# A change to a kernel

A Trainium2 kernel in raw Bass. Each change is traced through the code before it is run; then its result is given, and at the end why.

## The inputs

From the reference program:

~~~python
D_MODEL = 1024
BATCH = 1
SEQ = 256
DEPTH = 2
D_MIX = D_MODEL
POOL_WIDTH = D_MIX // 4
POOL_WINDOWS = (2, 4, 8, 16)
POOL_GROUP_DIM = POOL_WIDTH // len(POOL_WINDOWS)
NSA_WIDTH = D_MIX - POOL_WIDTH
N_Q_HEADS = 8
HEAD_DIM = NSA_WIDTH // N_Q_HEADS
N_KV_GROUPS = 2
HEADS_PER_GROUP = N_Q_HEADS // N_KV_GROUPS
KV_WIDTH = N_KV_GROUPS * HEAD_DIM
N_BRANCHES = 3
CMP_STRIDE = 16
CMP_BLOCK = 2 * CMP_STRIDE
SLC_BLOCK = 64
N_SELECT = 16
WINDOW = 512
Q_BLOCK = 128
D_FF = 2816
D_IN = POOL_WIDTH + NSA_WIDTH + 6 * KV_WIDTH + N_BRANCHES * N_Q_HEADS
ALPHA = (2.0 * DEPTH) ** 0.25
BETA = (8.0 * DEPTH) ** -0.25
LN_EPS = 1e-5
NEG_BIG = -1e30
SEL_BIG = 1e30
GRID_W = 64
CTX_LEN = 256
HEAD_DIM_2 = 64
A_Q_HEADS = 8
A_KV_HEADS = 2
B_HEADS = 4
B_KEY_DIM = 128
B_VAL_DIM = 128
HGRN_CHUNK = 32
C_HEADS = 16
NA_ROWS = 8
NA_COLS = 16
CONV_W = 3
ROPE_THETA = 10000.0
EPS = 1e-6
ATTN_SCALE = HEAD_DIM_2 ** -0.5
HGRN_SCALE = B_KEY_DIM ** -0.5
N_EVEN = (DEPTH + 1) // 2
def setup_inputs(seed=0):
    out = dict(first_inputs(seed))
    for name, value in second_inputs(seed + 1).items():
        if name != "x":
            out[name + "_2"] = value
    return out
def setup_inputs(seed=0):
    import zlib
    import numpy as np
    out = dict(_drawn_inputs(seed))
    spreads = {}
    factors = {'pool_scale': 8.0,
     'cmp_pos_k': 57.01,
     'cmp_pos_v': 8.0,
     'even_q_norm_2': 6.966,
     'even_k_norm_2': 8.0,
     'odd_rpb_2': 8.0,
     'ffn_conv_b_2': 4.206}
    for name, (base, spread) in spreads.items():
        noise = np.random.default_rng([zlib.crc32(name.encode()), seed]).standard_normal(out[name].shape)
        drawn = base * np.exp(spread * noise) if base else spread * noise
        out[name] = jnp.asarray(drawn.astype(out[name].dtype))
    for name, factor in factors.items():
        out[name] = (out[name] * factor).astype(out[name].dtype)
    return out
~~~

## The kernel

This version passes the check below. Parts that the changes do not touch are left out, as marked.

~~~python
from contextlib import ExitStack, contextmanager
import numpy as np
import concourse.bass as bass
from concourse import mybir
class Buffers:
    pass
class Conv:
    def __init__(self, tap, bias):
        self.tap, self.bias = tap, bias
F32 = mybir.dt.float32
F32R = mybir.dt.float32r
ALU = mybir.AluOpType
# ... lines 13 to 15 left out
P = 128
D = 1024
FT = D // P
S = 256
# ... lines 20 to 31 left out
HD = 96
NH = 8
NG = 2
HPG = NH // NG
KVW = NG * HD
STRIDE = 16
CBLK = 32
NC = S // STRIDE - 1
# ... lines 40 to 63 left out
PAR_TILES = 7
# ... lines 65 to 152 left out
    def __init__(self, eng, sem, base=0):
        self.eng, self.sem, self.base, self.n = eng, sem, base, 0
# ... lines 155 to 159 left out
    for dst, src in ahead:
# ... lines 161 to 192 left out
def ln_scalar(act, k, s, t, par_g, par_b):
# ... lines 194 to 196 left out
    def second_half(tt):
        act.wait_ge(s["ln_shift"], tt + 1)
        act.activation(t.z[:, tt, BANK:D], k.ps[:, 2 * tt + 1, :], ACT.Identity, bias=t.shift[:, tt:tt + 1],
                       scale=t.rstd[:, tt:tt + 1]).then_inc(s["z1_ready"], 1)
# ... lines 201 to 206 left out
def turned(k, f, bank=4):
# ... lines 208 to 216 left out
def ln_buffers(nc, ctx):
    def sb(name, shape):
        return ctx.enter_context(nc.sbuf_tensor(f"{name}_{nc.next_id()}", shape, F32))
# ... lines 220 to 228 left out
def post_scalar(act, k, s, t, st=0):
    if st == 0:
        act.activation(t.shift[:, 0:1], k.eps[:, 1:2], ACT.Sqrt)
    for tt in range(TT):
        made, at = st * TT + tt + 1, 4 * st + 2 * tt
# ... lines 234 to 241 left out
def post_scale(dve, k, s, t, st=0):
    for tt in range(TT):
        made, at = st * TT + tt + 1, 4 * st + 2 * tt
# ... lines 245 to 268 left out
class Norm:
# ... lines 270 to 275 left out
    def scale(self, f, st):
# ... lines 277 to 304 left out
    def spread(self, pe, s):
# ... lines 306 to 339 left out
class Begin:
# ... lines 341 to 347 left out
    def __init__(self, nc, ctx, k, w):
        self.k, self.w = k, w
        self.rows = ctx.enter_context(nc.sbuf_tensor("par_rows", [P, PAR_TILES, P], F32))
# ... lines 351 to 360 left out
    def load_vectors(self, act, s):
        w, rows = self.w, self.rows
        act.wait_ge(s["rows_zeroed"], 1)
        act.activation(self.warm[96:P, :], rows[96:P, 2, 0:1], ACT.Copy)
        for name, tile, r in self.VECTORS:
            a = w[name]
            src = a.rearrange("(r p) -> r p", p=P) if len(a.shape) == 1 else a.rearrange("l (r p) -> (l r) p", p=P)
            act.dma_start(rows[r:r + src.shape[0], tile, :], src).then_inc(s["rows_in"], 16)
    def load_rest(self, sp, s):
        w, rows = self.w, self.rows
        for dst, src in self.consts:
# ... lines 372 to 392 left out
    def turn_x(self, pe, s):
# ... lines 394 to 396 left out
        for f in range(FT):
            for tt in range(TT):
                at = f % 2 * S + tt * P
# ... lines 400 to 408 left out
    def turn_rest(self, pe, s, step):
# ... lines 410 to 415 left out
        if step in (2, 3):
# ... lines 417 to 421 left out
            for i in range(FT // 2):
                f = (step - 2) * (FT // 2) + i
                for tt in range(TT):
                    at = i % 2 * S + tt * P
# ... lines 426 to 450 left out
def ffn_phase(nc, k, w_gate, w_up, w_down, src, ln=None, conv=None, post=None, mod=None, loaded=None, ahead=(), reloads=False, begin=None, norm=None):
# ... lines 452 to 460 left out
    with ExitStack() as ctx:
        def sb(name, shape, dt=F32):
            return ctx.enter_context(nc.sbuf_tensor(f"{name}_{nc.next_id()}", shape, dt))
# ... lines 464 to 485 left out
        with phase(nc, names) as (block, s):
# ... lines 487 to 620 left out
            def _(act):
# ... lines 622 to 630 left out
                def step(t, n, fixed):
# ... lines 632 to 641 left out
                    else:
                        for a in range(2):
                            act.wait_ge(s["c_ready"], t * 2 + (a + 1))
                            act.activation(cv[n][:, a, :], c[n][:, a, :], ACT.Identity, bias=conv.bias(t, a),
                                           scale=conv.tap(1, t, a)).then_inc(s["mid_ready"], 1)
# ... lines 647 to 697 left out
            def _(dve):
# ... lines 699 to 708 left out
                def step(t, n, fixed):
# ... lines 710 to 719 left out
                    if conv is not None:
# ... lines 721 to 725 left out
                        for a in range(2):
                            dve.wait_ge(s["mid_step"], t * 4 + (a + 1))
                            dve.scalar_tensor_tensor(cv[n][:, a, 0:S - 1], c[n][:, a, 1:S], conv.tap(2, t, a),
                                                     cv[n][:, a, 0:S - 1], ALU.mult, ALU.add).then_inc(s["mid_step"], 1)
# ... lines 730 to 741 left out
                    dve.tensor_tensor(h_lo[n][:, :], hid[n][:, :], h_hi[n][:, :].bitcast(F32), ALU.subtract).then_inc(s["h_ready"], 1)
# ... lines 743 to 758 left out
                for f in range(FT if not norm else 0):
                    if begin:
                        dve.wait_ge(s["x_used"], f // 2 + 1)
                    dve.tensor_copy(x_hi[:, f, :], src(f)).then_inc(s["x_hi"], 1)
# ... lines 763 to 778 left out
def ffn_both_phase(nc, k, b, w_gate, w_up, w_down, conv, gains, loaded, ahead, l):
# ... lines 780 to 786 left out
    T = S + CTX
    with ExitStack() as ctx:
        def sb(name, shape, dt=F32):
            return ctx.enter_context(nc.sbuf_tensor(f"{name}_{nc.next_id()}", shape, dt))
# ... lines 791 to 807 left out
        with phase(nc, names) as (block, s):
# ... lines 809 to 847 left out
            def _(pe):
# ... lines 849 to 855 left out
                def first_gate_up():
                    for f in range(FT):
                        pe.wait_ge(s["x_hi"], f + 1)
                        for n in range(2):
                            for a in range(2):
                                if f == 0:
                                    pe.wait_ge(s["w_hi"], 2 * n + a + 1)
# ... lines 863 to 925 left out
            def _(act):
                def hi_gu(t, n, a, fixed):
                    if a == 0:
                        act.wait_ge(gu_in[n], 16 * (fixed - n) + 32 if fixed is not None else (t - n) * 16 + 32)
                    act.activation(gu_hi[n][:, a, :, :], wgu[n][:, a, :, :], ACT.Copy).then_inc(s["w_hi"], 1)
                def hi_dn(t, n, fixed):
                    act.wait_ge(dn_in[n], 8 * (fixed - n) + 16 if fixed is not None else (t - n) * 8 + 16)
                    act.activation(dn_hi[n][:, :], wdn[n][:, :], ACT.Copy).then_inc(s["w_hi"], 1)
# ... lines 934 to 941 left out
                def step(t, n, fixed):
# ... lines 943 to 945 left out
                    for a in range(2):
                        act.activation(cv[n][:, a, :, :].rearrange("p s t -> p (s t)"), gu(n, a), ACT.Identity, bias=conv.bias(t, a),
                                       scale=conv.tap(1, t, a)).then_inc(s["mid_ready"], 1)
# ... lines 949 to 975 left out
            def _(dve):
                def lo_gu(n, a, made, first=False):
                    dve.wait_ge(s["w_hi"], made)
# ... lines 979 to 983 left out
                def lo_dn(n, made):
                    dve.wait_ge(s["w_hi"], made)
                    dve.tensor_tensor(dn_lo[n][:, :], wdn[n][:, :], dn_hi[n][:, :].bitcast(F32), ALU.subtract).then_inc(s["dn_split"], 1)
                def lo_pair(i):
# ... lines 988 to 992 left out
                    dve.tensor_tensor(ch_lo[n][:, :, :], ctx_hid[:, 2 * i:2 * i + 2, :], ch_hi[n][:, :, :].bitcast(F32),
                                      ALU.subtract).then_inc(s["pair_lo"], 1)
                def step(t, n, fixed):
# ... lines 996 to 999 left out
                    for a in range(2):
                        dve.scalar_tensor_tensor(cv[n][:, a, :, 1:S], streams(n, a)[:, :, 0:S - 1], conv.tap(0, t, a),
                                                 cv[n][:, a, :, 1:S], ALU.mult, ALU.add).then_inc(s["mid_step"], 1)
                    for a in range(2):
                        dve.wait_ge(s["mid_step"], t * 4 + (a + 1))
                        dve.scalar_tensor_tensor(cv[n][:, a, :, 0:S - 1], streams(n, a)[:, :, 1:S], conv.tap(2, t, a),
                                                 cv[n][:, a, :, 0:S - 1], ALU.mult, ALU.add).then_inc(s["mid_step"], 1)
# ... lines 1007 to 1015 left out
                    dve.tensor_tensor(h_lo[n][:, :], hid[n][:, :], h_hi[n][:, :].bitcast(F32), ALU.subtract).then_inc(s["h_ready"], 1)
# ... lines 1017 to 1037 left out
def out_phase(nc, k, chunks, ln=None, post=None, ahead=(), stream=None, raw=None):
    names = ["w0_in", "w1_in", "w2_in", "hi_made", "lo_made", "chunk_done", "ahead_in"] + (LN_SEMS if ln else POST_SEMS)
    LAST = len(chunks) - 1
    SLOTS = 3
    with ExitStack() as ctx:
        def sb(name, shape):
            return ctx.enter_context(nc.sbuf_tensor(f"{name}_{nc.next_id()}", shape, F32R))
        w_hi, w_lo = sb("out_w_hi", [P, SLOTS, D]), sb("out_w_lo", [P, SLOTS, D])
        y_hi, y_lo = sb("out_y_hi", [P, SLOTS, S]), sb("out_y_lo", [P, SLOTS, S])
        t = ln_buffers(nc, ctx)
        if stream is not None:
            chunks = [(y, raw[:, n % SLOTS, :]) for n, y in enumerate(chunks)]
        with phase(nc, names) as (block, s):
# ... lines 1051 to 1060 left out
            def _(pe):
# ... lines 1062 to 1066 left out
                for n, (y, _) in enumerate(chunks):
                    rows, m = y.shape[0], n % SLOTS
                    if n == 0:
                        for p, (a, b) in enumerate(((y_hi, w_hi), (y_hi, w_lo), (y_lo, w_hi))):
                            pe.wait_ge(s["lo_made"] if p else s["hi_made"], p or 2)
                            for tt in range(TT):
                                for c in range(2):
                                    last = pe.matmul(k.ps[:, 2 * tt + c, :], a[0:rows, m, tt * P:(tt + 1) * P], b[0:rows, m, c * BANK:(c + 1) * BANK],
# ... lines 1075 to 1078 left out
                    for tt in range(TT):
                        for c in range(2):
                            for p, (a, b) in enumerate(((y_hi, w_hi), (y_hi, w_lo), (y_lo, w_hi))):
                                last = pe.matmul(k.ps[:, 2 * tt + c, :], a[0:rows, m, tt * P:(tt + 1) * P], b[0:rows, m, c * BANK:(c + 1) * BANK],
# ... lines 1083 to 1089 left out
            def _(act):
                for n, (y, moving) in enumerate(chunks):
                    rows, m = y.shape[0], n % SLOTS
# ... lines 1093 to 1096 left out
                    act.activation(w_hi[0:rows, m, :], moving, ACT.Copy).then_inc(s["hi_made"], 1)
                    act.activation(y_hi[0:rows, m, :], y, ACT.Copy).then_inc(s["hi_made"], 1)
# ... lines 1099 to 1103 left out
            def _(dve):
                for n, (y, moving) in enumerate(chunks):
                    rows, m = y.shape[0], n % SLOTS
                    dve.wait_ge(s["hi_made"], 2 * n + 1)
                    dve.tensor_tensor(w_lo[0:rows, m, :], moving, w_hi[0:rows, m, :].bitcast(F32), ALU.subtract).then_inc(s["lo_made"], 1)
                    dve.wait_ge(s["hi_made"], 2 * n + 2)
                    dve.tensor_tensor(y_lo[0:rows, m, :], y, y_hi[0:rows, m, :].bitcast(F32), ALU.subtract).then_inc(s["lo_made"], 1)
# ... lines 1111 to 1113 left out
                    post_vector(dve, k, s, t, *post)
def mixer1_columns():
    tok = [(U0, U0 + 256, 0), (VS0, VS0 + KVW, 256), (VW0, D_IN, 256 + KVW)]
    keys = [(KC0, KC0 + 2 * KVW, 0), (KS0, KS0 + KVW, 2 * KVW), (KW0, KW0 + KVW, 3 * KVW)]
# ... lines 1118 to 1124 stand in the diff
    names = ["x_hi", "piece_hi", "piece_lo", "w_in", "pool_in", "cmp_in", "pos_in", "tok_done", "tok_used", "feat_done", "feat_used", "q_done", "q_used",
             "pos_turned", "pos_ready", "blocks_ready", "taps_done", "taps_kept", "hid_done", "hid_ready", "rep_zeroed", "rep_ready", "v_done", "cmp_done", "band_done", "band_used",
             "mix_done", "gate_ready"]
    with ExitStack() as ctx:
        def sb(name, shape, dt=F32):
# ... lines 1130 to 1136 stand in the diff
        pos_rows = sb("pos_rows", [CBLK, 2, HD])
        pos = sb("pos_T", [HD, 2, CBLK])
        flat = sb("cmp_blocks", [HD, 2 * CBLK * NG * NC + TAP_COLS - NG * NC])
        blocks = flat[:, 0:2 * CBLK * NG * NC].rearrange("d (n c g b) -> d n c g b", n=2, c=CBLK, g=NG)
        part = sb("cmp_parts", [P, 2, HD])
        hidden = sb("cmp_hidden", [HD, 2, NG, NC])
        rep = sb("cmp_hidden_v", [HD, NG, HPG, 32])
        pool_w = sb("pool_w_b", [P, 2, POOL_C])
        band = spare[:, CBLK * HD:CBLK * HD + TT * len(POOL_WINDOWS) * S].rearrange("p (a g t) -> p a g t", a=TT, t=S)
# ... lines 1146 to 1155 stand in the diff
                    sp.dma_start(pos_rows[:, n, :], w[f"cmp_pos_{kv}"][l]).then_inc(s["pos_in"], 16)
                for dst, src in column_loads(w_q, w["w_in"].rearrange("l (f p) n -> l p f n", p=P)[l], mixer1_columns()[2]):
                    sp.dma_start(dst, src).then_inc(s["w_in"], 16)
                w1_in = [w[f"cmp_{kv}_w1"].rearrange("l (c d) j -> l d c j", d=HD)[l] for kv in "kv"]
                sp.dma_start(w1[0][:, :, :], w1_in[0]).then_inc(s["cmp_in"], 16)
                for n, kv in enumerate("kv"):
                    sp.dma_start(w2[:, n, :], w[f"cmp_{kv}_w2"][l]).then_inc(s["cmp_in"], 16)
                pw = w["pool_w"].rearrange("l (a b) c d -> l b c a d", b=2)
                for b in range(2):
                    sp.dma_start(pool_w[64 * b:64 * b + 64, :, :], pw[l, b]).then_inc(s["pool_in"], 16)
                sp.wait_ge(s["tok_done"], TT)
                sp.dma_start(band, w["c_band"]).then_inc(s["pool_in"], 16)
# ... lines 1168 to 1177 stand in the diff
                    for bank, col, n in ((tt, 0, 256 + KVW), (2 + tt, 256 + KVW, KVW + 3 * NH)):
                        for f in range(FT):
                            last = pe.matmul(k.ps[:, bank, 0:n], k.x_T[:, f, tt * P:(tt + 1) * P], m.w_tok[:, f, col:col + n],
                                             start=(f == 0), stop=(f == FT - 1), skip_group_check=True)
                    last = pe.matmul(k.ps[:, 2 + tt, KVW:KVW + 3 * NH], k.one_row[0:1, :], k.b_gate[0:1, :], start=False,
                                     stop=True, skip_group_check=True)
                    last.then_inc(s["tok_done"], 1)
                pe.wait_ge(s["pos_in"], 32)
# ... lines 1186 to 1207 stand in the diff
                        last = pe.matmul(k.ps[64 * (g % 2):64 * (g % 2) + 64, 2 + g // 2, 0:S], u_tok[:, tt, g * POOL_C:(g + 1) * POOL_C],
                                         band[:, tt, g, :], start=(tt == 0), stop=(tt == TT - 1), skip_group_check=True)
# ... lines 1210 to 1215 stand in the diff
                        at, j = (n * CBLK + c) * NG * NC, c % TAP_ROWS
                        last = pe.matmul(k.ps[j * TAP_COLS:(j + 1) * TAP_COLS, 4 + n, 0:HD], flat[:, at:at + TAP_COLS], w1[n][:, c, :],
                                         start=(c < TAP_ROWS), stop=(c >= CBLK - TAP_ROWS), skip_group_check=True)
                    last.then_inc(s["taps_done"], 1)
                pe.wait_ge(s["band_used"], 2)
                for g in range(4):
                    r = 64 * (g % 2)
# ... lines 1223 to 1234 stand in the diff
                                     skip_group_check=True)
                last.then_inc(s["v_done"], 1)
                pe.wait_ge(s["hid_ready"], 2)
                pe.matmul(k.ps[0:HD, 6, 0:NG * NC], w2[:, 0, :], hidden[:, 0, :, :].rearrange("d g b -> d (g b)"), start=True,
                          stop=True).then_inc(s["cmp_done"], 1)
            @block.gpsimd
            def _(pool):
                pool.memset(rep[:, :, :, :], 0.0).then_inc(s["rep_zeroed"], 1)
                pool.memset(m.kc_T[:, :, :], 0.0).then_inc(s["rep_zeroed"], 1)
                pool.memset(flat[:, 2 * CBLK * NG * NC:2 * CBLK * NG * NC + TAP_COLS - NG * NC], 0.0).then_inc(s["rep_zeroed"], 1)
            @block.scalar
            def _(act):
# ... lines 1247 to 1253 stand in the diff
                    hi(i)
                for tt in range(TT):
                    act.wait_ge(s["tok_done"], tt + 1)
# ... lines 1257 to 1270 stand in the diff
                        hi(i)
                    kept(i - 2)
                act.wait_ge(s["band_done"], 1)
                for a in range(2):
                    act.activation(pooled[:, a, :], k.ps[:, 2 + a, 0:S], ACT.Copy).then_inc(s["band_used"], 1)
                for n in (1, 0):
                    act.wait_ge(s["hid_done"], 2 - n)
                    act.activation(hidden[:, n, :, :].rearrange("d g b -> d (g b)"), k.ps[0:HD, n, 0:NG * NC], ACT.Gelu_apprx_tanh).then_inc(s["hid_ready"], 1)
                act.wait_ge(s["cmp_done"], 1)
                act.wait_ge(s["rep_zeroed"], 3)
                act.activation(m.kc_T[:, :, 0:NC], k.ps[0:HD, 6, 0:NG * NC].rearrange("d (g b) -> d g b", g=NG), ACT.Copy)
# ... lines 1282 to 1289 stand in the diff
                for i in range(2):
                    lo(i)
                dve.wait_ge(s["pos_turned"], 1)
                dve.tensor_copy(pos[:, :, :].rearrange("d n c -> d (n c)"), k.ps[0:HD, 7, 0:2 * CBLK]).then_inc(s["pos_ready"], 1)
                for tt in range(TT):
                    dve.wait_ge(s["tok_done"], tt + 1)
                    dve.tensor_copy(u_tok[:, tt, :], k.ps[:, tt, 0:256])
                    dve.tensor_copy(m.v_slc[:, tt, :], k.ps[:, tt, 256:256 + KVW]).then_inc(s["tok_used"], 2)
                    dve.wait_ge(s["gate_ready"], tt + 1)
# ... lines 1299 to 1315 stand in the diff
                    dve.tensor_copy(part[:, n, :], k.ps[:, 4 + n, 0:HD]).then_inc(s["taps_kept"], 1)
                dve.wait_ge(s["rep_zeroed"], 3)
                dve.wait_ge(s["hid_ready"], 1)
                dve.tensor_copy(rep[:, :, :, 0:NC], hidden[:, 1, :, :].unsqueeze(2).broadcast_to([HD, NG, HPG, NC])).then_inc(s["rep_ready"], 1)
# ... lines 1320 to 1323 left out
                for g in range(NG):
                    dve.tensor_tensor(m.v_blk[:, g, :, :], k.ps[:, 7, g * HD:(g + 1) * HD].unsqueeze(1).broadcast_to([P, HPG, HD]),
                                      k.unit[:, :].unsqueeze(2).broadcast_to([P, HPG, HD]), ALU.mult)
def mixer1_attend(nc, k, m, w, l):
    names = ["cs_done", "cs_kept", "c_done", "c_step", "c_exp", "c_zeroed", "c_ready", "ct_done", "ct_kept", "yc_done", "yc_kept", "s_done", "max_ready", "e_ready", "rs_step",
             "t_done", "t_kept", "pv_done", "sum_step", "y_turned", "y_kept", "out_w"]
    UNITS = [(h, tt) for h in range(NH) for tt in (1, 0)]
    NU = len(UNITS)
    BLOCKS = [(g, tt) for g in range(NG) for tt in (1, 0)]
    CHUNKS = [2 * ((c * P + P - 1) // HD) + 1 for c in range(NH * HD // P)]
    PAD = 32
    LAG = 4
    with ExitStack() as ctx:
        def sb(name, shape):
            return ctx.enter_context(nc.sbuf_tensor(f"{name}_{nc.next_id()}", shape, F32))
# ... lines 1339 to 1341 left out
        nmax_c, sums_c, rs_c = (sb(name, [P, TT, NH]) for name in ("nmax_c", "sums_c", "rs_c"))
        ec = sb("ec_b", [P, TT, NH, NC])
        ec_pad = sb("ec_pad", [P, TT, NH, PAD])
        ptc = sb("ptc_b", [P, TT * NG, P])
        cs = sb("c_by_block", [P, NG, S])
        y = sb("y_tok", [P, TT, NH * HD])
        with phase(nc, names) as (block, s):
# ... lines 1349 to 1361 left out
            cs_bank = k.ps[:, 7, :].rearrange("p (g t) -> p g t", g=NG)
            cp_bank = k.ps[:, 7, :].rearrange("p (a g n) -> p a g n", a=TT, g=NG)
            c_bank = k.ps[:, 7, :].rearrange("p (a h n) -> p a h n", a=TT, h=NH)[:, :, :, 0:NC]
            ct_bank = k.ps[:, 7, :].rearrange("p (i t) -> p i t", i=TT * NG)
            yc_bank = k.ps[:, 7, 0:HPG * HD]
            y_bank = k.ps[:, 7, 0:S]
            @block.tensor
            def _(pe):
                def compressed_by_block():
                    for g in range(NG):
                        for j in range(HPG):
                            last = pe.matmul(cs_bank[j * PAD:(j + 1) * PAD, g, :], m.kc_T[:, g, :], m.q_T[:, g * HPG + j, :], start=True, stop=True,
                                             skip_group_check=True)
                    last.then_inc(s["cs_done"], 1)
                def compressed():
                    pe.wait_ge(s["cs_kept"], 1)
                    for tt in range(TT):
                        for g in range(NG):
                            pe.matmul(cp_bank[:, tt, g, :], cs[:, g, tt * P:(tt + 1) * P], k.ident[:, :], start=(tt == 0 and g == 0), stop=False,
                                      skip_group_check=True)
                    pe.matmul(c_bank, k.ident[:, :], k.cmp_mask[:, :, :].unsqueeze(2).broadcast_to([P, TT, NH, NC]), start=False, stop=True,
# ... lines 1383 to 1448 left out
            def _(dve):
                c = Chain(dve, s["c_step"])
                def compressed_max():
                    dve.wait_ge(s["c_done"], 1)
                    c.link(dve.tensor_reduce(nmax_c[:, :, :], c_bank, AX.X, ALU.max))
                    dve.tensor_tensor(ec[:, :, :, :], c_bank, nmax_c[:, :, :].unsqueeze(3).broadcast_to([P, TT, NH, NC]),
                                      ALU.subtract).then_inc(s["c_step"], 1)
# ... lines 1456 to 1480 left out
                def add(u, b):
                    h, tt = UNITS[u]
                    part = y[:, tt, h * HD:(h + 1) * HD]
                    if b == 0:
                        dve.wait_ge(s["pv_done"], u + 1)
                        dve.wait_ge(s["rs_step"], 3 * u + 3)
                        dve.wait_ge(s["yc_kept"], BLOCKS.index((h // HPG, tt)) + 1)
                    else:
                        dve.wait_ge(s["sum_step"], 2 * u + 1)
                    dve.scalar_tensor_tensor(part, o_bank(u, b), rs[:, u, b:b + 1], part, ALU.mult, ALU.add).then_inc(s["sum_step"], 1)
# ... lines 1491 to 1503 left out
            def _(act):
                act.wait_ge(s["cs_done"], 1)
                act.activation(cs[:, :, :], cs_bank, ACT.Copy).then_inc(s["cs_kept"], 1)
                for u in range(NU + LAG + 2):
# ... lines 1508 to 1529 left out
                    if 3 <= u < 3 + len(BLOCKS):
                        g, tt = BLOCKS[u - 3]
                        act.wait_ge(s["yc_done"], u - 2)
                        act.activation(y[:, tt, g * HPG * HD:(g + 1) * HPG * HD], yc_bank, ACT.Copy).then_inc(s["yc_kept"], 1)
# ... lines 1534 to 1537 left out
def mixer1(nc, k, w, l, m, ffn_ahead):
    with ExitStack() as ctx:
        def sb(name, shape):
            return ctx.enter_context(nc.sbuf_tensor(f"{name}_{nc.next_id()}", shape, F32))
        m.q_T = sb("q_T", [HD, NH, S])
        m.k_T = sb("k_T", [HD, NG, 2, S])
# ... lines 1544 to 1558 left out
        for at, name, plus in ((1, "pre_mix", 1.0), (2, "post_mix", 0.0), (4, "pre_ffn", 1.0), (5, "post_ffn", 0.0)):
# ... lines 1560 to 1567 left out
class Bias:
    PER = 5
# ... lines 1570 to 1573 left out
        self.out, self.pick, self.rows, self.rows_T = out, pick, rows, rows_T
    def mask(self, pool, s):
        pool.memset(self.rows[:, :, DX:32], NEG).then_inc(s["bias_masked"], 1)
# ... lines 1577 to 1583 left out
    def products(self, pe, k, s, banks):
        pe.wait_ge(s["rpb_ready"], 1)
        m = BIAS_ROWS * CH
        for n in banks:
            if n >= 4:
                pe.wait_ge(s["bias_used"], n - 3)
            for c in range(n * self.PER, min((n + 1) * self.PER, GW)):
                at = c % self.PER * m
                last = pe.matmul(k.ps[:, 2 + n % 4, at:at + m], self.pick(c), self.rows_T[:, :], start=True, stop=True, skip_group_check=True)
            last.then_inc(s["bias_done"], 1)
    def keep(self, eng, copy, k, s, banks):
        for n in banks:
            m = min(self.PER, GW - n * self.PER)
            eng.wait_ge(s["bias_done"], n + 1)
# ... lines 1598 to 1602 left out
def prenorm_phase(nc, k, b, l, streams, ahead=(), first=False, bias=None):
    names = ["sq_done", "acc_step", "acc_done", "sum_done", "std_done", "r_done", "scaled", "n_done", "ahead_in"]
    names += Bias.SEMS if bias else []
    c0, n = streams[0] * S, len(streams) * S
    ALONE, ADDED, OWN = (0, 1, 2), (3, 4), (5, 6, 7)
    with ExitStack() as ctx:
        def sb(name, shape):
            return ctx.enter_context(nc.sbuf_tensor(f"{name}_{nc.next_id()}", shape, F32))
        sq = sb("squares", [P, FT, n])
        total, std, r = sq[:, 5, :], sq[:, 6, :], sq[:, 7, :]
        with phase(nc, names) as (block, s):
# ... lines 1614 to 1616 left out
            def affine(f, st):
                at = f
# ... lines 1619 to 1623 left out
            def _(act):
                for f in ALONE + ADDED:
                    act.activation(sq[:, f, :], k.x_T[:, f, c0:c0 + n], ACT.Square).then_inc(s["sq_done"], 1)
# ... lines 1627 to 1629 left out
                act.activation(std, k.ps[:, 0, 0:n], ACT.Sqrt, bias=k.eps[:, 1:2], scale=1.0 / D).then_inc(s["std_done"], 1)
# ... lines 1631 to 1635 left out
                for f in range(FT):
                    act.wait_ge(s["n_done"], f + 1)
                    for st in streams:
                        if (f, st) not in by_vector:
                            h, scale, shift = affine(f, st)
# ... lines 1641 to 1660 left out
            def _(dve):
# ... lines 1662 to 1680 left out
                for f in range(FT + 1):
                    if f < FT:
                        dve.tensor_tensor(b.h_T[:, f, c0:c0 + n], k.x_T[:, f, c0:c0 + n], r, ALU.mult).then_inc(s["n_done"], 1)
                    for st in streams:
                        if (f - 1, st) in by_vector:
                            dve.wait_ge(s["n_done"], f)
                            h, scale, shift = affine(f - 1, st)
# ... lines 1688 to 1690 left out
def gqa_buffers(nc, ctx, w):
    def sb(name, shape):
        return ctx.enter_context(nc.sbuf_tensor(f"{name}_{nc.next_id()}", shape, F32))
# ... lines 1694 to 1696 left out
    m.k_T = sb("gqa_k_T", [P, GKV, S + CTX])
# ... lines 1698 to 1705 left out
def gqa_project(nc, k, b, m, hgrn):
# ... lines 1707 to 1709 left out
    with ExitStack() as ctx:
        def sb(name, shape):
            return ctx.enter_context(nc.sbuf_tensor(f"{name}_{nc.next_id()}", shape, F32))
# ... lines 1713 to 1782 left out
def gqa_attend(nc, k, b, m, ahead):
# ... lines 1784 to 1786 left out
    SETS = [(j, g) for j in range(NP) for g in range(GKV)]
    UNITS = [(i, tt) for i in range(len(SETS)) for tt in range(TILES)]
    NU = len(UNITS)
    with ExitStack() as ctx:
        def sb(name, shape):
            return ctx.enter_context(nc.sbuf_tensor(f"{name}_{nc.next_id()}", shape, F32))
        q_T = sb("gqa_q_T", [P, len(SETS), S + CTX])
# ... lines 1794 to 1796 left out
        with phase(nc, names) as (block, s):
# ... lines 1798 to 1810 left out
            def _(pe):
                def scores(u):
# ... lines 1813 to 1817 left out
                    for hh in range(2):
                        rows = slice(HD2 * hh, HD2 * hh + HD2)
# ... lines 1820 to 1832 left out
                def values(u):
# ... lines 1834 to 1838 left out
                    for c in range(n):
                        for hh in range(2):
                            rows = slice(HD2 * hh, HD2 * hh + HD2)
# ... lines 1842 to 1856 left out
            def _(dve):
                def scale(u):
# ... lines 1859 to 1900 left out
def odd_attend(nc, k, b, w, wq, spare, ahead):
# ... lines 1902 to 1907 left out
    Q, K, V = range(3)
    ITEMS = [(V, 0), (V, 1), (K, 0), (Q, 0), (K, 1), (Q, 1)]
    FIRST = 4
    with ExitStack() as ctx:
        def sb(name, shape, dt=F32):
            return ctx.enter_context(nc.sbuf_tensor(f"{name}_{nc.next_id()}", shape, dt))
        h_hi, h_lo = sb("odd_h_hi", [P, FT, S + CTX], F32R), sb("odd_h_lo", [P, FT, S + CTX], F32R)
        w_hi, w_lo = (sb(f"odd_w_{x}", [P, 3, FT, 2, P], F32R) for x in ("hi", "lo"))
        T = S + CTX
        q_T = spare[:, 0:2 * S].rearrange("p (a n) -> p a n", a=2)
        k_T = spare[:, 2 * S:2 * S + 2 * T].rearrange("p (a n) -> p a n", a=2)
        at = 2 * S + 2 * T
# ... lines 1920 to 1923 left out
        with phase(nc, names) as (block, s):
            qk_in, v_in = [s["wqk0_in"], s["wqk1_in"]], [s["wv0_in"], s["wv1_in"]]
            cols = odd_columns(w)
            O_BANK, Q_BANK, K_BANK, V_BANK = 4, 5, 6, 7
# ... lines 1928 to 1964 left out
            def _(pe):
                SPLITS = ((w_hi, h_hi), (w_hi, h_lo), (w_lo, h_hi))
                def project(item, p):
                    bank, to = (Q_BANK, S) if item == Q else (K_BANK, T)
                    pe.wait_ge(s["w_lo"], split_count(item, p))
                    if p:
                        pe.wait_ge(s["proj_used"], proj_count(item, p - 1))
                    for f in range(FT):
                        for i, (wt, h) in enumerate(SPLITS):
                            last = pe.matmul(k.ps[:, bank, 0:to], wt[:, item, f, p % 2, :], h[:, f, 0:to], start=(f == 0 and i == 0),
                                             stop=(f == FT - 1 and i == 2))
                    last.then_inc(s["proj_done"], 1)
# ... lines 1977 to 2005 left out
                def scores(u):
# ... lines 2007 to 2010 left out
                    for hh in range(2):
                        rows = slice(HD2 * hh, HD2 * hh + HD2)
# ... lines 2013 to 2022 left out
                def values(u):
# ... lines 2024 to 2028 left out
                    for c in range(4):
                        for hh in range(2):
                            rows = slice(HD2 * hh, HD2 * hh + HD2)
# ... lines 2032 to 2060 left out
            def _(dve):
# ... lines 2062 to 2073 left out
                def scale(u):
# ... lines 2075 to 2177 left out
def hgrn_buffers(nc, ctx, w):
    def sb(name, shape):
        return ctx.enter_context(nc.sbuf_tensor(f"{name}_{nc.next_id()}", shape, F32))
# ... lines 2181 to 2189 left out
WRING = 3
# ... lines 2191 to 2195 left out
def hgrn_phase(nc, k, b, w, m, ahead):
# ... lines 2197 to 2207 left out
    SLOTS = [(K0, 0), (K0, 1), (K1, 0), (K1, 1), (Q, 0), (Q, 1), (VG01, 0), (VG01, 1), (VG23, 0), (VG23, 1)]
    LAST = BH - 1
    with ExitStack() as ctx:
        def sb(name, shape, dt=F32):
            return ctx.enter_context(nc.sbuf_tensor(f"{name}_{nc.next_id()}", shape, dt))
# ... lines 2213 to 2215 left out
        w_hi, w_lo = sb("hgrn_w_hi", [P, FT, WRING, P], F32R), sb("hgrn_w_lo", [P, FT, WRING, P], F32R)
# ... lines 2217 to 2236 left out
        with phase(nc, names) as (block, s):
# ... lines 2238 to 2263 left out
            def cross(d):
                l0, l1 = order(d, 0)
                c0, c1 = order(d, 1)
# ... lines 2267 to 2272 left out
            def _(sp):
                for p in range(RAWRING, 5 * BH):
                    sp.wait_ge(s["w_lo"], p - RAWRING + 1)
                    dst, src = hgrn_load(m, w, p)
# ... lines 2277 to 2565 left out
            def _(dve):
# ... lines 2567 to 2614 left out
                def cross_operands(i):
                    dve.wait_ge(s["side_done"], unit(i, NU - 1))
                    dve.wait_ge(s["tot_ready"], unit(i, NU - 1))
                    for d in range(2):
                        l0, l1 = order(d, 0)
                        c0, c1 = order(d, 1)
# ... lines 2621 to 2666 left out
def out_both_phase(nc, k, b, l, stream, raw):
# ... lines 2668 to 2670 left out
    with ExitStack() as ctx:
        def sb(name, shape, dt=F32R):
            return ctx.enter_context(nc.sbuf_tensor(f"{name}_{nc.next_id()}", shape, dt))
        w_hi, w_lo = sb("both_w_hi", [P, FT, D]), sb("both_w_lo", [P, FT, D])
# ... lines 2675 to 2678 left out
        with phase(nc, names) as (block, s):
# ... lines 2680 to 2687 left out
            def _(pe):
                for st in range(2):
                    for n in range(FT):
# ... lines 2691 to 2696 left out
                        for tt in range(TT):
                            at = st * S + tt * P
# ... lines 2699 to 2721 left out
def second_block(nc, k, w):
    with ExitStack() as ctx:
        def sb(stack, name, shape):
            return stack.enter_context(nc.sbuf_tensor(f"{name}_{nc.next_id()}", shape, F32))
# ... lines 2726 to 2747 left out
        with ExitStack() as outer:
# ... lines 2749 to 2754 left out
            rows = out_rows("even_w_out_2")
            hgrn_phase(nc, k, b, w, hgrn, [(out_raw[:, n, :], rows[n]) for n in range(OUT_SLOTS)])
        out_both_phase(nc, k, b, 0, rows, out_raw)
        with ExitStack() as outer:
# ... lines 2759 to 2769 left out
            rows = out_rows("odd_w_out_2")
# ... lines 2771 to 2774 left out
def build(nc, w, out):
    with ExitStack() as ctx:
        def sb(name, shape):
            return ctx.enter_context(nc.sbuf_tensor(f"{name}_{nc.next_id()}", shape, F32))
        k = Buffers()
        k.ps = ctx.enter_context(nc.psum_tensor("ps", [P, 8, BANK], F32))
# ... lines 2781 to 2813 left out
        for l in range(DEPTH):
# ... lines 2815 to 2817 left out
            with ExitStack() as inner:
                m = Buffers()
                m.w_tok = inner.enter_context(nc.sbuf_tensor(f"w_in_tok_{l}", [P, FT, 256 + 2 * KVW + 3 * NH], F32))
                m.w_keys = inner.enter_context(nc.sbuf_tensor(f"w_in_keys_{l}", [P, FT, 4 * KVW], F32))
# ... lines 2822 to 2835 left out
        rows = ctx.enter_context(nc.sbuf_tensor("out_rows", [P, TT, D], F32))
# ... lines 2837 to 2875 left out
~~~

## The check

Each version is built for the chip and then run in the instruction-level simulator with its race detector on. The run must end, and the outputs must be finite and agree with the reference within bounds. A version can fail by a data race, a semaphore race, a deadlock, NaN or inf, wrong values, a read of memory that it has not written, or a refusal by the build. The simulator fills memory that was never written with NaN and refuses most reads of bytes that still belong to an earlier tile. The race detector takes semaphore waits and drains, with what follows from them, as order. Queue order serves between TensorE's matmuls and transposes, except in the row-tile case below; on another engine it does not order a compute instruction's write after an earlier compute instruction's read, whatever the distance. It also counts as data races, when nothing orders them, two engines on one PSUM bank and 32-partition quadrant, reads included; two matmuls from different row tiles of one tiling mode into one bank and quadrant; and two Pool instructions in which different Q7 cores both read or both write the same 16 partitions, the cores being counted from each operand's start partition. A wait on an engine's compute instruction covers its earlier compute instructions. Most reads of SBUF or PSUM bytes last written under another tensor's name are refused, padding included.

## Change 1, to the kernel above

~~~diff
--- before.py
+++ after.py
@@ -1118,7 +1118,12 @@
     return tok, keys, [(Q0, Q0 + NH * HD, 0)]
 def column_loads(dst, src, columns):
     return [(dst[:, :, at:at + c1 - c0], src[:, :, c0:c1]) for c0, c1, at in columns]
-PIECES = 4 + NH // 2
+SHARE = P - HD
+PER_SPREAD = HD // SHARE
+KEY_TILES = [(0, 4), (1, 4), (2, 4), (3, 7), (5, 7), (6, 7)]
+QUERY_TILES = [(h, PER_SPREAD) for h in range(PER_SPREAD)] + [(HPG + h, HPG + PER_SPREAD) for h in range(PER_SPREAD)]
+NKT, NQT = len(KEY_TILES), len(QUERY_TILES)
+PIECES = NKT + NQT
 TAP_COLS = 32
 TAP_ROWS = P // TAP_COLS
 def mixer1_project(nc, k, m, w, l):
@@ -1130,7 +1135,7 @@
             return ctx.enter_context(nc.sbuf_tensor(f"{name}_{nc.next_id()}", shape, dt))
         w_q = sb("w_in_q", [P, FT, NH * HD])
         x_hi, x_lo = sb("mix_x_hi", [P, FT, S], F32R), sb("mix_x_lo", [P, FT, S], F32R)
-        w_hi, w_lo = sb("mix_w_hi", [P, 2, FT, KVW], F32R), sb("mix_w_lo", [P, 2, FT, KVW], F32R)
+        w_hi, w_lo = sb("mix_w_hi", [P, 2, FT, P], F32R), sb("mix_w_lo", [P, 2, FT, P], F32R)
         spare = m.w_tok[:, :, :].rearrange("p f n -> p (f n)")
         w1 = [sb("cmp_w1_b", [HD, CBLK, HD]), spare[0:HD, 0:CBLK * HD].rearrange("d (c j) -> d c j", j=HD)]
         w2 = sb("cmp_w2_b", [HD, 2, HD])
@@ -1146,10 +1151,19 @@
         u_tok = sb("u_tok", [P, TT, 256])
         pooled = sb("pooled", [P, 2, S])
         with phase(nc, names) as (block, s):
-            def piece(i):
-                return m.w_keys[:, :, i * KVW:(i + 1) * KVW] if i < 4 else w_q[:, :, (i - 4) * KVW:(i - 3) * KVW]
+            def pieces(i):
+                src = m.w_keys if i < NKT else w_q
+                own, spread = KEY_TILES[i] if i < NKT else QUERY_TILES[i - NKT]
+                at = spread * HD + i % PER_SPREAD * SHARE
+                return (slice(0, HD), src[:, :, own * HD:(own + 1) * HD]), (slice(HD, P), src[:, :, at:at + SHARE])
             def piece_used(eng, i):
-                eng.wait_ge(s["feat_done"] if i < 4 else s["q_done"], i + 1 if i < 4 else i - 3)
+                eng.wait_ge(s["feat_done"] if i < NKT else s["q_done"], i + 1 if i < NKT else i - NKT + 1)
+            def key_out(i):
+                return k.ps[:, 4 + i // 2, i % 2 * S:(i % 2 + 1) * S]
+            def query_out(n):
+                return k.ps[:, n // 2 % 2, n % 2 * S:(n % 2 + 1) * S]
+            def share_rows(i):
+                return slice(i % PER_SPREAD * SHARE, (i % PER_SPREAD + 1) * SHARE)
             @block.sync
             def _(sp):
                 for n, kv in enumerate("kv"):
@@ -1168,10 +1182,10 @@
                 sp.dma_start(w1[1], w1_in[1]).then_inc(s["cmp_in"], 16)
             @block.tensor
             def _(pe):
-                def project(i, a, out):
+                def project(i, out):
                     for f in range(FT):
                         for p, (wt, x) in enumerate(((w_hi, x_hi), (w_hi, x_lo), (w_lo, x_hi))):
-                            last = pe.matmul(out, wt[:, i % 2, f, a * HD:(a + 1) * HD], x[:, f, :], start=(f == 0 and p == 0),
+                            last = pe.matmul(out, wt[:, i % 2, f, :], x[:, f, :], start=(f == 0 and p == 0),
                                              stop=(f == FT - 1 and p == 2), skip_group_check=True)
                     return last
                 for tt in range(TT):
@@ -1186,22 +1200,16 @@
                 for n in range(2):
                     last = pe.transpose(k.ps[0:HD, 7, n * CBLK:(n + 1) * CBLK], pos_rows[:, n, :], k.ident[0:CBLK, 0:CBLK])
                 last.then_inc(s["pos_turned"], 1)
-                for n in range(4):
-                    if n == 3:
-                        pe.wait_ge(s["pos_ready"], 1)
-                    pe.wait_ge(s["piece_lo"], n + 1)
-                    for g in range(NG):
-                        last = project(n, g, k.ps[0:HD, 4 + n, g * S:(g + 1) * S])
-                    last.then_inc(s["feat_done"], 1)
-                for n in range(NH // 2):
-                    if n < 2:
+                for n in range(NKT):
+                    pe.wait_ge(s["piece_lo"], 2 * n + 2)
+                    project(n, key_out(n)).then_inc(s["feat_done"], 1)
+                for n in range(NQT):
+                    if n < 4:
                         pe.wait_ge(s["tok_used"], 4 * TT)
                     else:
-                        pe.wait_ge(s["q_used"], n - 1)
-                    pe.wait_ge(s["piece_lo"], n + 5)
-                    for a in range(2):
-                        last = project(n + 4, a, k.ps[0:HD, n % 2, a * S:(a + 1) * S])
-                    last.then_inc(s["q_done"], 1)
+                        pe.wait_ge(s["q_used"], 2 * (n - 4) + 2)
+                    pe.wait_ge(s["piece_lo"], 2 * (n + NKT) + 2)
+                    project(n + NKT, query_out(n)).then_inc(s["q_done"], 1)
                 pe.wait_ge(s["pool_in"], 48)
                 for g in range(4):
                     for tt in range(TT):
@@ -1210,6 +1218,7 @@
                 last.then_inc(s["band_done"], 1)
                 pe.wait_ge(s["cmp_in"], 64)
                 pe.wait_ge(s["blocks_ready"], 8)
+                pe.wait_ge(s["feat_used"], NKT + 2)
                 pe.wait_ge(s["rep_zeroed"], 3)
                 for n in (1, 0):
                     for c in range(CBLK):
@@ -1223,12 +1232,11 @@
                     last = pe.matmul(k.ps[r:r + 64, 2 + g // 2, S:2 * S], pool_w[r:r + 64, g // 2, :], pooled[r:r + 64, g // 2, :],
                                      start=True, stop=True, skip_group_check=True)
                 last.then_inc(s["mix_done"], 1)
-                pe.wait_ge(s["q_used"], NH // 2)
+                pe.wait_ge(s["q_used"], 2 * NQT)
                 for n in (1, 0):
                     pe.wait_ge(s["taps_kept"], 2 - n)
                     pe.matmul(k.ps[0:HD, n, 0:TAP_COLS], part[:, n, :], k.pick[:, :], start=True, stop=True,
                               skip_group_check=True).then_inc(s["hid_done"], 1)
-                pe.wait_ge(s["feat_used"], 2)
                 pe.wait_ge(s["rep_ready"], 1)
                 for g in range(NG):
                     last = pe.matmul(k.ps[:, 7, g * HD:(g + 1) * HD], rep[:, g, :, :].rearrange("d r b -> d (r b)"), w2[:, 1, :], start=True, stop=True,
@@ -1247,7 +1255,8 @@
                 def hi(i):
                     if i >= 2:
                         piece_used(act, i - 2)
-                    act.activation(w_hi[:, i % 2, :, :], piece(i), ACT.Copy).then_inc(s["piece_hi"], 1)
+                    for to, src in pieces(i):
+                        act.activation(w_hi[:, i % 2, :, to], src, ACT.Copy).then_inc(s["piece_hi"], 1)
                 for f in range(FT):
                     act.activation(x_hi[:, f, :], k.x_T[:, f, 0:S], ACT.Copy).then_inc(s["x_hi"], 1)
                 for i in range(2):
@@ -1257,14 +1266,16 @@
                     act.activation(m.gates[:, tt, :], k.ps[:, 2 + tt, KVW:KVW + 3 * NH], ACT.Sigmoid).then_inc(s["gate_ready"], 1)
                     act.activation(m.v_win[:, tt, :], k.ps[:, 2 + tt, 0:KVW], ACT.Copy).then_inc(s["tok_used"], 2)
                 def kept(i):
-                    if i in (2, 3):
+                    if i < NKT:
                         act.wait_ge(s["feat_done"], i + 1)
-                        act.activation(m.k_T[:, :, i - 2, :], k.ps[0:HD, 4 + i, :].rearrange("d (g t) -> d g t", g=NG), ACT.Copy).then_inc(s["feat_used"], 1)
-                    elif i >= 4:
-                        n = i - 4
+                        for head, to, rows in ((KEY_TILES[i][0], slice(0, HD), slice(0, HD)), (KEY_TILES[i][1], share_rows(i), slice(HD, P))):
+                            if head >= 2 * NG:
+                                act.activation(m.k_T[to, head % NG, head // NG - 2, :], key_out(i)[rows, :], ACT.Copy).then_inc(s["feat_used"], 1)
+                    else:
+                        n = i - NKT
                         act.wait_ge(s["q_done"], n + 1)
-                        act.activation(m.q_T[:, 2 * n:2 * n + 2, :].rearrange("d h t -> d (h t)"), k.ps[0:HD, n % 2, :], ACT.Copy,
-                                       scale=HD ** -0.5).then_inc(s["q_used"], 1)
+                        for head, to, rows in ((QUERY_TILES[n][0], slice(0, HD), slice(0, HD)), (QUERY_TILES[n][1], share_rows(n), slice(HD, P))):
+                            act.activation(m.q_T[to, head, :], query_out(n)[rows, :], ACT.Copy, scale=HD ** -0.5).then_inc(s["q_used"], 1)
                 act.wait_ge(s["w_in"], 16)
                 for i in range(2, PIECES + 2):
                     if i < PIECES:
@@ -1282,8 +1293,9 @@
             @block.vector
             def _(dve):
                 def lo(i):
-                    dve.wait_ge(s["piece_hi"], i + 1)
-                    dve.tensor_tensor(w_lo[:, i % 2, :, :], piece(i), w_hi[:, i % 2, :, :].bitcast(F32), ALU.subtract).then_inc(s["piece_lo"], 1)
+                    for n, (to, src) in enumerate(pieces(i)):
+                        dve.wait_ge(s["piece_hi"], 2 * i + n + 1)
+                        dve.tensor_tensor(w_lo[:, i % 2, :, to], src, w_hi[:, i % 2, :, to].bitcast(F32), ALU.subtract).then_inc(s["piece_lo"], 1)
                 for f in range(FT):
                     dve.wait_ge(s["x_hi"], f + 1)
                     dve.tensor_tensor(x_lo[:, f, :], k.x_T[:, f, 0:S], x_hi[:, f, :].bitcast(F32), ALU.subtract)
@@ -1299,17 +1311,17 @@
                     g_cmp = m.gates[:, tt, :].rearrange("p (h b) -> p h b", b=3)[:, :, 0]
                     dve.tensor_scalar(g_cmp, g_cmp, k.any_cmp[:, tt:tt + 1], None, ALU.mult)
                 dve.wait_ge(s["pos_ready"], 1)
-                for n in range(2):
-                    lo(2 + n)
-                    dve.wait_ge(s["feat_done"], n + 1)
-                    for g in range(NG):
-                        toks = k.ps[0:HD, 4 + n, g * S:(g + 1) * S].rearrange("d (b c) -> d c b", c=STRIDE)
-                        for half in range(2):
-                            c0 = half * STRIDE
-                            dve.tensor_tensor(blocks[:, n, c0:c0 + STRIDE, g, :], toks[:, :, half:half + NC],
-                                              pos[:, n, c0:c0 + STRIDE].unsqueeze(2).broadcast_to([HD, STRIDE, NC]),
-                                              ALU.add).then_inc(s["blocks_ready"], 1)
-                for i in range(4, PIECES):
+                for i in range(2 * NG):
+                    lo(2 + i)
+                    n, g = i // NG, i % NG
+                    dve.wait_ge(s["feat_done"], i + 1)
+                    toks = key_out(i)[0:HD, :].rearrange("d (b c) -> d c b", c=STRIDE)
+                    for half in range(2):
+                        c0 = half * STRIDE
+                        dve.tensor_tensor(blocks[:, n, c0:c0 + STRIDE, g, :], toks[:, :, half:half + NC],
+                                          pos[:, n, c0:c0 + STRIDE].unsqueeze(2).broadcast_to([HD, STRIDE, NC]),
+                                          ALU.add).then_inc(s["blocks_ready"], 1)
+                for i in range(2 * NG + 2, PIECES):
                     lo(i)
                 for n in (1, 0):
                     dve.wait_ge(s["taps_done"], 2 - n)
~~~

### Trace

1. Hunks in order.
- Constants: `SHARE` = 32, `PER_SPREAD` = 3, `NKT` = `NQT` = 6, `PIECES` = 12.
- `w_hi`, `w_lo` shrink from `KVW` = 192 to 128 columns.
- `pieces`, `key_out`, `query_out`, `share_rows`: new helpers, `piece_used` recounted; banks 4 to 6 for keys, banks 0 and 1 for queries, all 128 partitions.
- `project`: one 128-column stationary, one output.
- PE loops: six key tiles, six query tiles; waits on `piece_lo`, `tok_used`, `q_used` recounted; `pos_ready` wait dropped.
- `feat_used` wait moved ahead of the tap matmuls, value `NKT + 2`.
- `q_used` wait becomes `2 * NQT`.
- Old `feat_used` wait removed before the bank 7 matmuls.
- `hi`: two activations per piece.
- `kept`: copies from rows 0:96 and 96:128 into `m.k_T`, `m.q_T`.
- `lo`: two subtractions per piece.
- Vector block loop: four trips over `key_out(i)`.

2. Columns. `keys` holds eight heads of 96: 0,1 compressed K, 2,3 compressed V, 4,5 selected, 6,7 window. Tile 0: own 0:96, `at` = 384; tile 2: `at` = 448, ending at 480, the end of head 4. Tile 3: `at` = 672; tile 5: 736:768, and `m.w_keys` has 4·192 = 768 columns. Query piece i = 6+n has i % 3 = n % 3, so `at` agrees with `share_rows(n)`. Piece 6: 288:320; piece 11: own head 6, `at` = 736. All in bounds.

3. Destinations. `m.k_T[to, head % NG, head // NG - 2, :]`: head 4 gives (0,0), 5 gives (1,0), 6 gives (0,1), 7 gives (1,1), the old layout. Heads 4 and 7 are filled in rows 0:32, 32:64, 64:96. `m.q_T` gets heads 0,1,2,4,5,6 whole and 3,7 in three shares. Every byte is written. The shares read PSUM from partition 96 and write SBUF from partition 0, 32 or 64, 32 partitions each; the Trainium skill does not say whether a ScalarE copy may shift partitions, so this stays an open build question.

4. Counts. `piece_hi` and `piece_lo` rise by 2 per piece, 24 in all; `lo(i)` waits 2i+1, 2i+2; PE waits 2n+2, last 2·11+2 = 24. `feat_used`: tiles 0 to 3 give one increment each, tiles 4 and 5 two each, total 8 = `NKT + 2`. `q_used` totals 12. `blocks_ready` is 4·2 = 8, as the unchanged wait needs. `hi(i)` overwrites slot i % 2 after `piece_used(act, i - 2)`: i = 7 waits `feat_done` 6, i = 8 waits `q_done` 1, i = 11 waits `q_done` 4. `lo(i)` inherits that through `piece_hi`. The slot reuse is closed by those waits.

5. Bank map. `key_out`: tiles 0,1 in bank 4 (columns 0:256, 256:512), 2,3 in bank 5, 4,5 in bank 6. `query_out`: n = 0,1 bank 0; 2,3 bank 1; 4,5 bank 0. Before, one step filled a whole bank and incremented once. Now each half bank has its own increment. The Trainium skill, "PSUM — Partial Sum Buffer", states that two engines on one bank and quadrant collide even at disjoint columns, and that two reads collide too. Question: does a reader of the first half overlap the writer of the second?

6. PE key loop. n = 0 waits `piece_lo` 2, writes bank 4 left, `feat_done` 1. n = 1 waits only `piece_lo` 4, given by `lo(1)` at the start, and writes bank 4 right on all four quadrants. Nothing else holds it.

7. ScalarE against that write. In `for i in range(2, PIECES + 2)`, trip i = 2 runs `hi(2)`, then `kept(0)`: `act.wait_ge(s["feat_done"], i + 1)` with value 1. Head 0 is below `2 * NG` and skipped; head 4 is copied from `key_out(0)[96:128]`, bank 4, quadrant 3. The wait covers tile 0 only. PE's tile 1 writes bank 4, quadrant 3. Is the read after tile 1? ScalarE's earlier waits are `tok_done`, `w_in` and `feat_done` 1; none follows tile 1. Is it before tile 1? PE waits on `piece_lo` 4, which derives from `hi(1)`, earlier than `kept(0)`. No order exists in either direction.

8. VectorE against the same write. Trip i = 0: `lo(2)` waits `piece_hi` 5 and 6, from `hi(2)`, which follows `feat_done` 1; then `dve.wait_ge(s["feat_done"], i + 1)` with value 1, and two `tensor_tensor` read `key_out(0)[0:HD]`, bank 4, quadrants 0 to 2. Tile 1 writes those quadrants of bank 4 with no wait on `blocks_ready`, and its `piece_lo` 4 precedes these reads. A second unordered pair. VectorE (quadrants 0 to 2) against ScalarE (quadrant 3) is disjoint for tiles 0 to 3, since `head >= 2 * NG` skips the own rows there.

9. Middle and last trips. Tile 3 waits `piece_lo` 8 from `lo(3)`, issued before the trip i = 2 reads of bank 5; `kept(2)` also reads bank 5 after `feat_done` 3 only. `kept(4)` reads bank 6 after `feat_done` 5 while tile 5 waits on `piece_lo` 12 alone. Queries: `kept(6)` reads bank 0 left after `q_done` 1, while n = 1 writes bank 0 right after `tok_used` 8 and `piece_lo` 16. n = 4 waits `q_used` 2, covering query 0, whereas `kept(7)` reads bank 0 right and raises `q_used` to 4; `piece_lo` 22 comes from `hi(10)`, issued after `kept(7)` on ScalarE, so by the check's rule that a wait covers earlier instructions this one pair is ordered. n = 5 against `kept(10)` repeats the conflict.

10. Removed waits. `pos_ready` guarded bank 7, which keys no longer use; the later bank 7 matmuls follow `rep_ready`, a VectorE increment after the `pos` copy. The tap matmuls overwrite banks 4 and 5 after `blocks_ready` 8 and `feat_used` 8, which cover both readers.

11. Deadlock. Tile 2 needs `lo(2)`, needing `hi(2)`, needing `feat_done` 1. `lo(5)` needs `hi(5)`, `feat_done` 4, tile 3, `lo(3)`. Each dependency points two pieces back, so the chain advances to piece 11. SBUF use falls by 2·2·8·64·4 = 8 KiB per partition.

12. Weighing. Indices, counts and coverage hold, and no wait cycle appears. The partition-shifted copy of step 3 is a possible build refusal with no printed line against it. The unordered accesses to bank 4 in steps 7 and 8 exist on every schedule and come at the first key pair, ahead of those in banks 5, 6, 0 and 1. The forecast is a data race in the form of a PSUM bank conflict between PE's tile 1 and the readers of `key_out(0)`.

Verdict before the run: it fails with a data race (chance of passing: 4 in 100).

### Result

The version failed with a data race.

~~~text
PsumBankConflict: PSUM bank conflict (core 0): Activation READ(ps) and the earlier PE WRITE(ps) both use PSUM bank 4, partitions 96-127, and nothing orders them: the earlier instruction is PE instruction #1204 and engine Activation is only synchronized with PE instructions through #1185.
Prior Instruction I-1591 :  PE Matmult out=[dt.float32@ps_set+2304:[[4096, 128], [1, 256]]] in=[dt.float32r@mix_x_hi_1450_set+1536:[[2048, 128], [1, 256]], dt.float32r@mix_w_hi_1452_set+1792:[[2048, 128], [1, 128]]] start_tensor_calc=False stop_tensor_calc=False tile_size=(128, 128) tile_position=(0, 0) 
Current Instruction I-1975 : ACT Activation wait:S[feat_done_1474]>=1 out=[dt.float32@k_T_1442_set:[[1024, 32], [1, 256]]] in=[dt.float32@ps_set+395264:[[4096, 32], [1, 256]], 0, 1, 0] func=ActivationFunctionType.Copy  update:S[feat_used_1475]++1
~~~

## Trying a fix

Step 7 found this: Activation READ(ps), waiting `feat_done` 1, on bank 4, partitions 96-127, against a later tile's Matmult at columns 256:512, PE #1204 beyond #1185. Steps 8 and 9 name further siblings. Pairing through `key_out` and `query_out` needs separate banks plus waits for readers before reuse.

~~~diff
--- before.py
+++ after.py
@@ -1160,7 +1160,7 @@
                 eng.wait_ge(s["feat_done"] if i < NKT else s["q_done"], i + 1 if i < NKT else i - NKT + 1)
             def key_out(i):
-                return k.ps[:, 4 + i // 2, i % 2 * S:(i % 2 + 1) * S]
+                return k.ps[:, 4 + i % 3, 0:S]
             def query_out(n):
-                return k.ps[:, n // 2 % 2, n % 2 * S:(n % 2 + 1) * S]
+                return k.ps[:, n % 2, 0:S]
             def share_rows(i):
                 return slice(i % PER_SPREAD * SHARE, (i % PER_SPREAD + 1) * SHARE)
@@ -1202,11 +1202,14 @@
                 last.then_inc(s["pos_turned"], 1)
                 for n in range(NKT):
+                    if n >= 3:
+                        pe.wait_ge(s["blocks_ready"], 2 * (n - 2))
+                        pe.wait_ge(s["feat_used"], n - 2)
                     pe.wait_ge(s["piece_lo"], 2 * n + 2)
                     project(n, key_out(n)).then_inc(s["feat_done"], 1)
                 for n in range(NQT):
-                    if n < 4:
+                    if n < 2:
                         pe.wait_ge(s["tok_used"], 4 * TT)
                     else:
-                        pe.wait_ge(s["q_used"], 2 * (n - 4) + 2)
+                        pe.wait_ge(s["q_used"], 2 * (n - 2) + 2)
                     pe.wait_ge(s["piece_lo"], 2 * (n + NKT) + 2)
                     project(n + NKT, query_out(n)).then_inc(s["q_done"], 1)
~~~

Key tiles 3 to 5 reuse banks 4 to 6 only after `blocks_ready` 2, 4, 6 and `feat_used` 1, 2, 3; query n reuses its bank after both copies of query n - 2. Those reads precede any wait on the new tile, so no cycle appears. Tiles 0 to 3 keep VectorE and ScalarE in different quadrants. The main remaining risk is a hidden fault in left-out lines; the shifted copy reached simulation. Chance of passing: 88 in 100.

The patched version passed the check.

The run confirms that the patched version builds and passes the check; it was not run on a chip. The patch cures the fault. It gives up packing two tiles into one bank, and some overlap: query 2 now waits for both copies of query 0, where the change let queries 0 to 3 go ahead on `tok_used` and `piece_lo`. No run tested the key waits and the query waits apart. By the printed code the added key waits are not needed, although the try asked for them. Tile n waits for `piece_lo` from `lo(n)`, which VectorE issues after its reads of tile n - 3, and `lo(n)` waits for `hi(n)`, which ScalarE issues after `kept(n - 3)`. The query waits are needed: `piece_lo` for query 2 comes from `hi(8)`, issued before `kept(6)` copies query 0.

## Why change 1 failed

The rule comes from the Trainium skill, "PSUM — Partial Sum Buffer": two engines must be ordered per bank and 32-partition quadrant, even at disjoint columns. The earlier kernel was protected because `feat_done` rose only after both `g` halves of a bank were written, and `q_done` likewise after both `a` halves.

A chip would be harmed when the accesses overlap in time. The page reports status 1004 and mostly wrong data for colliding readers.

The trace in hindsight. Step 7 decided it, on the bank map of step 5, and it holds.

The doubt of steps 3 and 12 about the partition-shifted ScalarE copy is settled for the build and the simulator, since the patched version keeps `kept` unchanged and passes. The further pairs in steps 8 and 9 follow from the code, but the message does not report them, so as failures they are not run.

To carry over. When a change splits one PSUM bank into parts that each get their own completion increment, check each reader of the first part against the matmuls that fill the next part, by bank and quadrant, since disjoint columns give no protection.
